# A change to a kernel

A Trainium2 kernel in raw Bass for eight cores. Each change is traced through the code before it is run; then its result is given, and at the end why.

## The inputs

From the reference program:

~~~python
D_MODEL = 1024
BATCH = 8
SEQ = 4096
DEPTH = 1
MLA_HEADS = 8
MLA_NOPE_DIM = 64
MLA_ROPE_DIM = 32
MLA_V_DIM = 64
MLA_Q_RANK = 384
MLA_KV_RANK = 256
MLA_QK_DIM = MLA_NOPE_DIM + MLA_ROPE_DIM
RET_HEADS = 4
RET_QK_DIM = 64
RET_V_DIM = 128
CHUNK = 128
Q_BLOCK = 128
MLA_WIDTH = MLA_HEADS * MLA_V_DIM
RET_WIDTH = RET_HEADS * RET_V_DIM
D_MIX = MLA_WIDTH + RET_WIDTH
IN_SPLITS = (MLA_Q_RANK, MLA_KV_RANK, MLA_ROPE_DIM,
             RET_HEADS * RET_QK_DIM, RET_HEADS * RET_QK_DIM, RET_WIDTH, RET_WIDTH)
IN_COLS = sum(IN_SPLITS)
D_FF = ((8 * D_MODEL + 3 * 256 - 1) // (3 * 256)) * 256
ROPE_BASE = 10000.0
EPS = 1e-6
kernel_name = "hybrid_mla_retention_sandwich_adaln"
def setup_inputs(seed: int = 0) -> dict:
    key = jax.random.key(seed)
    ks = jax.random.split(key, 24)
    L = DEPTH
    nrm = lambda k, shape, fan_in: jax.random.normal(k, shape, jnp.float32) * fan_in ** -0.5
    gain = lambda k, n: 1.0 + 0.05 * jax.random.normal(k, (L, n), jnp.float32)
    return {
        "x": jax.random.normal(ks[0], (BATCH, SEQ, D_MODEL), jnp.float32),
        "c": jax.random.normal(ks[1], (BATCH, D_MODEL), jnp.float32),
        "positions": (jax.random.randint(ks[2], (BATCH, 1), 0, 512, jnp.int32)
                      + jnp.arange(SEQ, dtype=jnp.int32)[None, :]),
        "w_ada": 0.5 * nrm(ks[3], (L, D_MODEL, 6 * D_MODEL), D_MODEL),
        "b_ada": 0.01 * jax.random.normal(ks[4], (L, 6 * D_MODEL), jnp.float32),
        "pre_norm_mix": gain(ks[5], D_MODEL),
        "w_in": nrm(ks[6], (L, D_MODEL, IN_COLS), D_MODEL),
        "q_a_norm": gain(ks[7], MLA_Q_RANK),
        "w_q_b": nrm(ks[8], (L, MLA_Q_RANK, MLA_HEADS * MLA_QK_DIM), MLA_Q_RANK),
        "kv_a_norm": gain(ks[9], MLA_KV_RANK),
        "w_kv_b": nrm(ks[10], (L, MLA_KV_RANK, MLA_HEADS * (MLA_NOPE_DIM + MLA_V_DIM)), MLA_KV_RANK),
        "mla_out_norm": gain(ks[11], MLA_WIDTH),
        "ret_gn_gain": gain(ks[12], RET_WIDTH),
        "w_out": nrm(ks[13], (L, D_MIX, D_MODEL), D_MIX),
        "post_norm_mix": gain(ks[14], D_MODEL),
        "pre_norm_ffn": gain(ks[15], D_MODEL),
        "w_gate": nrm(ks[16], (L, D_MODEL, D_FF), D_MODEL),
        "w_up": nrm(ks[17], (L, D_MODEL, D_FF), D_MODEL),
        "w_down": nrm(ks[18], (L, D_FF, D_MODEL), D_FF),
        "post_norm_ffn": gain(ks[19], D_MODEL),
    }
~~~

## The kernel

This version passes the check below. Parts that the changes do not touch are left out, as marked.

~~~python
import contextlib
import numpy as np
import concourse.bass as bass
import concourse.mybir as mybir
from concourse.bass_utils import run_bass_kernel_spmd
F32 = mybir.dt.float32
BF16 = mybir.dt.bfloat16
I32 = mybir.dt.int32
AF = mybir.ActivationFunctionType
ALU = mybir.AluOpType
T = 4096
D = 1024
NSB = 8
NTB = 32
DFF = 2816
NJ = 22
NZ = 2208
EPS = 1e-6
PI = float(np.pi)
TURN = 6.283185
SCALE = float(96 ** -0.5)
BASE = 16512
MAGIC = 12582912.0
GROUPS = [(0, 384), (384, 288), (672, 512), (1184, 512), (1696, 512)]
FCUTS = [(i * 512, 512) for i in range(5)] + [(2560, 256)]
ORDER = [7, 6, 5, 4, 3, 2, 1, 0]
ADA_AT = {5: 6, 8: 7, 11: 8, 14: 9, 16: 4, 18: 5, 20: 10, 22: 11}
def bcast(v, dims):
    return bass.AP(v.tensor, v.offset, [list(v.ap[0])] + [list(d) for d in dims])
def sm(m, name, i=None):
    a, n = {"gpre1": (0, 8), "gpre2": (8, 8), "qg": (16, 3), "kvg": (19, 2), "og": (21, 8), "bada": (29, 48), "dec": (77, 2), "epw": (79, 4)}[name]
    return m.smallc[:, a:a + n] if i is None else m.smallc[:, a + i:a + i + 1]
SHARED = {
# ... lines 34 to 39 left out
HOME = {n: k for k, v in SHARED.items() for n in v}
class Sig:
    def __init__(self, sem, name, known):
        self.sem, self.name, self.known = sem, name, known
        self.n = 0
        self.counts = {}
    def up(self, name, key, by):
        self.n += by
        assert (name, key) not in self.counts, (name, key)
        self.counts[name, key] = self.n
        return self.sem, by
class Port:
    def __init__(self, sig, name):
        self.sig, self.name = sig, name
    def up(self, key, by=1):
        return self.sig.up(self.name, key, by)
    def at(self, key):
        return self.sig.sem, 1 if self.sig.known is None else self.sig.known[self.name, key]
class Sigs:
    def __init__(self, nc, ctx, counts):
        self.nc, self.ctx, self.known = nc, ctx, counts
        self.sigs = {}
    def __getitem__(self, name):
        home = HOME.get(name, name)
        if home not in self.sigs:
            self.sigs[home] = Sig(self.ctx.enter_context(self.nc.semaphore(home)), home, None if self.known is None else self.known[home])
        return Port(self.sigs[home], name)
    def counts(self):
        return {k: s.counts for k, s in self.sigs.items()}
class Eng:
    def __init__(self, e):
        self.e = e
        self.passed = {}
    def wait_ge(self, sem, n):
        if self.passed.get(sem.name, 0) < n:
            self.passed[sem.name] = n
            self.e.wait_ge(sem, n)
    def matmul(self, out, lhsT, rhs, start, stop, **kw):
        return self.e.matmul(out, lhsT=lhsT, rhs=rhs, start=start, stop=stop, **kw)
    def transpose(self, out, in_, identity):
        return self.e.transpose(out=out, in_=in_, identity=identity)
    def act(self, out, in_, func, **kw):
        return self.e.activation(out=out, in_=in_, func=func, **kw)
    def tt(self, out, a, b, op):
        return self.e.tensor_tensor(out=out, in0=a, in1=b, op=op)
    def ts(self, out, a, s1, op0, s2=None, op1=None):
        if s2 is None:
            return self.e.tensor_scalar(out=out, in0=a, scalar1=s1, scalar2=None, op0=op0)
        return self.e.tensor_scalar(out=out, in0=a, scalar1=s1, scalar2=s2, op0=op0, op1=op1)
    def stt(self, out, a, s, b, op0, op1):
        return self.e.scalar_tensor_tensor(out=out, in0=a, scalar=s, in1=b, op0=op0, op1=op1)
    def cp(self, out, in_):
        return self.e.tensor_copy(out=out, in_=in_)
    def memset(self, ap, v):
        return self.e.memset(ap, v)
    def bn_stats(self, out, in_):
        return self.e.bn_stats(out=out, in_=in_)
    def bn_aggr(self, out, in_):
        return self.e.bn_aggr(out=out, in_=in_)
    def reciprocal(self, out, in_):
        return self.e.reciprocal(out=out, in_=in_)
    def dma(self, out, in_):
        return self.e.dma_start(out=out, in_=in_)
    def dmat(self, out, in_):
        return self.e.dma_start_transpose(out=out, in_=in_)
class Mem:
    def __init__(self, nc, psum):
        self.nc = nc
        self.n = 0
        self.PP = psum
        self.PS = [p[:, i * 512:(i + 1) * 512] for p in psum for i in range(2)]
        self.PB = [p.bitcast(BF16) for p in self.PS]
        K = 1024
        sb = self.sb
        self.at = 0
        c = self.small
        self.identb = c("identb", 128, BF16)
        self.trib = c("trib", 128, BF16)
        self.smallc = c("smallc", 83, F32)
        self.scb = c("scb", 8, BF16)
        self.cT, self.a1, self.sh1, self.a2, self.sh2, self.ogh = (c(n, 8, F32) for n in ("cT", "a1", "sh1", "a2", "sh2", "ogh"))
        self.mhalf, self.wk = (c(n, 4, F32) for n in ("mhalf", "wk"))
        self.quart = c("quart", 1, F32)
        self.invr = c("invr", 1, F32)
        self.xst = [c("xst", 2, F32) for i in range(2)]
        self.lst = [c("lst", 4, F32) for i in range(2)]
        self.ba = [c("ba", 8, F32) for i in range(2)]
        self.gs = [c("gs", 8, F32) for i in range(2)]
        self.yss, self.yrs = (c(n, 4, F32) for n in ("yss", "yrs"))
        self.rc = [c("rc", 4, F32) for i in range(2)]
        self.bag = [c("bag", 4, F32) for i in range(2)]
        self.st3 = [c("st3", 4, F32) for i in range(2)]
        self.xst2 = [c("xst2", 2, F32) for i in range(2)]
        assert self.at <= 2048, self.at
        self.Dm = sb("Dm", 2048, 512, F32)
        self.G1b = sb("G1b", 4096, D, F32)
        KB, VB, E, Z = 8 * K, 72 * K, 105 * K, 120 * K
        self.KT = [sb("KT", KB + t * 8 * K, 4096, BF16) for t in range(NSB)]
        self.V = [sb("V", VB + t * 4224, 2112, BF16) for t in range(NSB)]
        off = KB
        self.W1 = []
        for a, n in GROUPS:
            self.W1.append(sb("W1", off, 8 * n, BF16))
            off += 16 * n
        off = KB + 35 * K + 512
        self.hT = [sb("hT", off + i * 8 * K, 4096, BF16) for i in range(2)]
        self.wab = self.hT
        self.St = sb("St", off + 16 * K, 32 * 96, F32)
        self.waf = [sb("waf", VB + i * 16 * K, 4096, F32) for i in range(3)]
        self.wadab = sb("wadab", E, 4096, BF16)
        self.bb = sb("bb", E + 8 * K, 512, F32)
        self.gp = sb("gp", E + 10 * K, 512, F32)
        self.cqT = [sb("cqT", Z + i * 3 * K, 1536, BF16) for i in range(2)]
        self.ckT = [sb("ckT", Z + 6 * K + i * 2 * K, 1024, BF16) for i in range(2)]
        self.kpT = [sb("kpT", Z + 10 * K + i * K, 512, BF16) for i in range(2)]
        self.fC = sb("fC", Z + 12 * K, 512, F32)
        self.fS = sb("fS", Z + 14 * K, 512, F32)
        self.fN = sb("fN", Z + 16 * K, 512, F32)
        self.x = [sb("xt", Z + 18 * K + i * 4 * K, D, F32) for i in range(4)]
        self.xn = [sb("xn", Z + 34 * K + i * 2 * K, D, BF16) for i in range(6)]
        self.Ct = sb("Ct", Z + 46 * K, 32 * 48, F32)
        R = Z + 52 * K
        self.turn = sb("turn", R, 1536, F32)
        self.whole = sb("whole", R + 6 * K, 1536, F32)
        self.size = sb("size", R + 12 * K, 1536, F32)
        self.posr = sb("posr", R + 18 * K, 512, I32)
        self.posrf = sb("posrf", R + 20 * K, 512, F32)
        self.fturn = sb("fturn", R + 22 * K, 512, F32)
        self.fwhole = sb("fwhole", R + 24 * K, 512, F32)
        self.fsize = sb("fsize", R + 26 * K, 512, F32)
        self.posk = sb("posk", R + 28 * K + 256, 32, I32)
        self.posf = sb("posf", R + 28 * K + 512, 32, F32)
        self.invt = sb("invt", R + 28 * K, 48, F32)
        self.identf = sb("identf", R + 29 * K, 128, F32)
        self.trif = sb("trif", R + 29 * K + 512, 128, F32)
        self.r1 = sb("r1", R, 512, F32)
        self.r2 = sb("r2", R + 2 * K, 512, F32)
        X = VB + 24 * K
        def ring(m, name, at, ex, cols, dt, size):
            return [sb(name, at + i * size if i < m else ex + (i - m) * size, cols, dt) for i in range(4)]
        self.rqk = ring(3, "rqk", R + 4 * K, X, 512, BF16, K)
        self.sg = ring(3, "sg", R + 11 * K, X + K, 512, F32, 2 * K)
        self.cqn = ring(2, "cqn", R + 33 * K, X + 3 * K, 384, BF16, 768)
        self.ckn = ring(1, "ckn", R + 35 * K + 256, X + 3 * K + 1536, 256, BF16, 512)
        self.kpn = ring(2, "kpn", off + 28 * K + 256, X + 6 * K, 32, BF16, 64)
        self.rv = [sb("rv", R + 7 * K + i * K, 512, BF16) for i in range(4)]
        self.scm = sb("scm", R + 19 * K, 512, BF16)
        self.bd = [sb("bd", R + 20 * K + i * K, 512, BF16) for i in range(3)]
        self.rkT = [sb("rkT", R + 23 * K + i * 512, 256, BF16) for i in range(3)]
        self.Sf = sb("Sf", R + 25 * K, 256, F32)
        self.Sbf = [sb("Sbf", R + 26 * K + i * 512, 256, BF16) for i in range(2)]
# ... lines 191 to 216 left out
        self.ynb = [self.ynb2 + [y.bitcast(BF16)[:, i * 512:(i + 1) * 512] for i in range(2)] for y in self.Y]
        self.yT = [sb("yT", VB + 7 * 4224 + i * 2 * K, 1024, BF16) for i in range(2)]
        self.xt3 = [sb("xt3", KB + 56 * K + i * 4 * K, D, F32) for i in range(2)]
        self.bst = [sb("bst", R + 34 * K + i * 64, 12, F32) for i in range(2)]
        self.ybs = sb("ybs", R + 34 * K + 128, 24, F32)
        self.yba = sb("yba", R + 34 * K + 256, 8, F32)
        v = [VB + i * 4224 for i in range(8)]
        k = [KB + i * 8 * K for i in range(8)]
        self.Wg = [sb("Wg", o, 4096 if i < 5 else 2048, BF16) for i, o in enumerate((k[6], k[4], k[2], Z + 34 * K, Z + 18 * K, E + 8 * K))]
        self.Wu = [sb("Wu", o, 4096 if i < 5 else 2048, BF16) for i, o in enumerate((k[5], k[3], k[1], E, k[0], v[2]))]
# ... lines 227 to 235 left out
    def small(self, name, cols, dt):
        self.at += 32 * (-(-cols * (2 if dt == BF16 else 4) // 32))
        return self.sb(name, self.at - 32 * (-(-cols * (2 if dt == BF16 else 4) // 32)), cols, dt)
    def sb(self, name, off, cols, dt):
        self.n += 1
        assert off + cols * (2 if dt == BF16 else 4) <= 212800, (name, off)
        return self.nc.alloc_sbuf_tensor_at(f"{name}_{self.n}", [128, cols], dt, offset=BASE + off)[:, :]
    def rg(self, lst, m, tb):
        return lst[tb] if tb < 4 else lst[tb % m]
# ... lines 245 to 270 left out
    def __init__(self, banks, free):
        self.banks, self.free, self.n = banks, free, 0
    def take(self, sig, key):
        b = self.banks[self.n % len(self.banks)]
        self.n += 1
        was = []
        for x in b if isinstance(b, tuple) else (b,):
            if x in self.free:
                was.append(self.free[x])
            self.free[x] = sig, key
        return b, was
class Take:
    def __init__(self, sig, key):
        self.sig, self.key = sig, key
def short(si):
    return si >= 5
def copied(si):
    return not short(si + 1)
def qn_sig(s, pair):
    return "qn_act" if (s, pair) == (7, 0) or short(ORDER.index(s) - 1) and s < 7 else "qn"
def kg_sig(pair, t):
    return "kg_act" if pair == 0 and t % 2 == 0 else "kg_dve"
def yT_sig(si):
    return "yT_act" if short(si + 1) and si < 7 else "yT"
def score_items():
    out = []
    for si, s in enumerate(ORDER):
        for h in range(8):
            k = 4 * s
            if short(si):
                it = [((0, kb, 0),) for kb in range(k + 1)] + [((0, k + 1, 128), (384, k + 3, 384)), ((0, k + 2, 256),)]
            else:
                it = [((0, kb, 0), (512, kb + 1, 0)) for kb in range(0, k, 2)]
                it += [((0, k, 0), (512, k + 1, 128)), ((0, k + 2, 256), (256, k + 3, 384))]
            out += [(si, h, parts, n == 0, n == len(it) - 1) for n, parts in enumerate(it)]
    return out
ITEMS = score_items()
LAST = [max(i for i, x in enumerate(ITEMS) if x[0] == si) for si in range(NSB)]
LAG = 3
def cost(u):
    return {"kg": 512, "qn": 512, "qpe": 512, "oproj": 512, "opre": 1024}.get(u[0], 0)
def pieces(u, n, take):
    return [u + (c, n, take if c == 0 else None) for c in range(n)]
def outproj(si):
    def half(j, hf):
        t = Take("mixc" if copied(si) else "mix", (si, j, hf))
        return pieces(("oproj", si, j, hf), 8, t)
# ... lines 318 to 331 left out
def q_steps(s):
    n = [pieces(("qn", s, pair), 3, Take(qn_sig(s, pair), (s, pair))) for pair in range(4)]
    r = [pieces(("qpe", s, q4, sw), 3, Take("qt", (s, q4, sw))) for q4 in range(2) for sw in range(2)]
    return r[0] + r[1] + n[0] + n[1] + r[2] + r[3] + n[2] + n[3] + ([("ql", s - 1)] if s else [])
def weave(units, other):
    q = iter(other)
    out = []
    for u in units:
        out.append(u if u else next(q, None))
    return [u for u in out if u] + list(q)
# ... lines 342 to 349 left out
    def place(u):
        if u[0] == "opre":
            u = u[:-1] + (fr.take(u[-1].sig, u[-1].key),)
        elif isinstance(u[-1], Take):
            u = u[:-1] + (fr.take(u[-1].sig, u[-1].key),)
            held[u[:-3]] = u[-1][0]
        elif u[-1] is None:
            u = u[:-1] + ((held[u[:-3]], []),)
        if u[0] == "ofin":
            u += tuple(held["oproj", u[1], u[2], hf] for hf in range(2))
        p.append(u)
    def kg(pair, t):
        return pieces(("kg", pair, t), 2, Take(kg_sig(pair, t), (t, pair)))
# ... lines 363 to 446 left out
FLOADS = {1: [("u", 3), ("g", 5)], 2: [("g", 0)], 3: [("u", 0)], 4: [("g", 1)], 5: [("u", 1)], 6: [("g", 2), ("u", 5)], 7: [("u", 2), ("g", 4)]}
DLOADS = {8: 0, 10: 1, 12: 3, 14: 4, 17: 5}
LATE = {6: [("g", 3)]}
def p_banks(plan):
    z = [(s[1], s[2]) for s in plan if s[0] == "z"]
    return {k: i % 4 for i, k in enumerate(z)}, {k: z[i - 4] if i >= 4 else None for i, k in enumerate(z)}
def pe_project(pe, m, G, plan):
    PS, PB = m.PS, m.PB
# ... lines 455 to 461 left out
    for ch in range(4):
        wab = m.wab[ch % 2]
        for e in ("dve", "act", "pool"):
            pe.wait_ge(*G["wab_" + e].at(ch))
        for q in range(4):
            for k in range(8):
                x = pe.matmul(PS[7][:, ch * 4 + q:ch * 4 + q + 1], wab[:, k * 512 + q * 128:k * 512 + (q + 1) * 128], m.scb[:, k:k + 1], k == 0, k == 7)
        x.then_inc(*G["ada_full"].up(ch))
    pe_steps(pe, m, G, plan)
def pe_steps(pe, m, G, plan, banks=p_banks(p_plan())):
    PS, PB = m.PS, m.PB
    zb, zprev = banks
    for kind, *a in plan:
        if kind == "z":
            t, g = a
            sb, j = t // 4, t % 4
            hT = m.hT[sb % 2]
            n = GROUPS[g][1]
            if sb == 0:
                pe.wait_ge(*G["hT0_act"].at(0))
# ... lines 482 to 570 left out
def pe_attend(pe, m, G, plan):
    PS, PB = m.PS, m.PB
    def free(was):
        for name, key in was:
            pe.wait_ge(*G[name].at(key))
    for kind, *a in plan:
# ... lines 577 to 591 left out
        elif kind in ("qn", "qpe"):
# ... lines 593 to 605 left out
        elif kind == "S":
# ... lines 607 to 612 left out
            Q = m.Q[si % 2]
# ... lines 614 to 643 left out
        elif kind == "oproj":
            si, j, hf, c, n, (bk, was) = a
            free(was)
            pe.wait_ge(*G[yT_sig(si)].at((si, j)))
            pe.wait_ge(*G["wo"].at(15))
            x = pe.matmul(PS[bk], m.yT[j % 2][:, c * 128:(c + 1) * 128], m.Wo[c][:, hf * 512:(hf + 1) * 512], c == 0, c == 7)
            if c == 7:
                x.then_inc(*G["mix_full"].up((si, j, hf)))
        elif kind == "gu":
            n, jj, *bks = a
            g_, q = jj // 4, jj % 4
            w = 4 if g_ < 5 else 2
            h2T = m.h2T[n % 2]
            pe.wait_ge(*G["fh"].at((n, 7)))
            pe.wait_ge(*G[f"wgu{g_}_in"].at(("g" if g_ == 3 else "u", g_)))
            for nm, W, (bk, was) in (("g", m.Wg, bks[0]), ("u", m.Wu, bks[1])):
                free(was)
                for c in range(8):
                    x = pe.matmul(PS[bk], W[g_][:, c * w * 128 + q * 128:c * w * 128 + (q + 1) * 128], bcast(h2T[:, c * 128:c * 128 + 1], [[D, 4], [1, 128]]), c == 0, c == 7)
                x.then_inc(*G["gate" if nm == "g" else "up"].up((n, jj)))
        elif kind == "dn":
            n, j, *bks = a
            pe.wait_ge(*G["h1"].at((n, NJ - 1)))
            for hf, (bk, was) in enumerate(bks):
                free(was)
                for q in range(NJ):
                    pe.wait_ge(*G[f"wd{q // 8}_in"].at(("d", q // 8 * 2 + 1)))
                    x = pe.matmul(PS[bk], m.h1T[q][:, j * 128:(j + 1) * 128], m.Wd[q // 4][:, q % 4 * D + hf * 512:q % 4 * D + (hf + 1) * 512], q == 0, q == NJ - 1)
                x.then_inc(*G["down"].up((n, j, hf)))
def act_project(act, m, G, plan):
    PS, PB = m.PS, m.PB
    act.wait_ge(*G["small_in"].at("all"))
    act.act(m.scb, m.cT, AF.Silu).then_inc(*G["scb"].up(0))
    act_x(act, m, G, "xq", 0)
    act_x(act, m, G, "xq", 1)
    act_x(act, m, G, "xs", 0)
    act_x(act, m, G, "xq", 2)
    act_x(act, m, G, "xs", 1)
    act_x(act, m, G, "xq", 3)
    act_x(act, m, G, "xs", 2)
    act_x(act, m, G, "xs", 3)
    for ch in range(4):
        act.wait_ge(*G[f"ada_in{ch % 3}"].at(ch))
        if ch > 1:
            act.wait_ge(*G["ada_full"].at(ch - 2))
        act.act(m.wab[ch % 2][:, 1024:2048], m.waf[ch % 3][:, 1024:2048], AF.Copy).then_inc(*G["wab_act"].up(ch))
        if ch == 1:
            act.wait_ge(*G["turn"].at(0))
            act.act(m.size, m.turn, AF.Abs).then_inc(*G["size"].up(0))
            act.wait_ge(*G["turn"].at(1))
            act.act(m.fsize, m.fturn, AF.Abs).then_inc(*G["size"].up(1))
            act.wait_ge(*G["size"].at(1))
            act.act(m.Ct, m.size, AF.Sin, scale=-TURN, bias=m.quart)
            S4 = m.St.rearrange("p (t f) -> p t f", t=32)
            s3 = m.turn.rearrange("p (t f) -> p t f", t=32)
            act.act(S4[:, :, 0:32], s3[:, :, 0:32], AF.Sin, scale=-TURN)
            act.act(S4[:, :, 32:64], s3[:, :, 0:32], AF.Sin, scale=TURN)
            act.act(S4[:, :, 64:80], s3[:, :, 32:48], AF.Sin, scale=-TURN)
            act.act(S4[:, :, 80:96], s3[:, :, 32:48], AF.Sin, scale=TURN)
            act.act(m.fC, m.fsize, AF.Sin, scale=-TURN, bias=m.quart)
            act.act(m.fS, m.fturn, AF.Sin, scale=TURN)
            act.act(m.fN, m.fturn, AF.Sin, scale=-TURN).then_inc(*G["tables"].up(0))
    act.wait_ge(*G["a1"].at(0))
    for j in range(4):
        act.wait_ge(*G["xT_full"].at(j))
    for c in (2, 3, 6, 7):
        x = act.act(bcast(m.hT[0][:, c * 128:c * 128 + 1], [[D, 4], [1, 128]]), PB[c // 2][:, c % 2 * 512:c % 2 * 512 + 512].rearrange("p (j n) -> p j n", j=4),
                    AF.Identity, scale=m.a1[:, c:c + 1], bias=m.sh1[:, c:c + 1])
    x.then_inc(*G["hT0_act"].up(0))
    act_steps(act, m, G, plan)
def act_x(act, m, G, kind, t):
    xt, xn, st = m.x[t % 4], m.xn[t % 6], m.xst[t % 2]
    if kind == "xq":
        act.wait_ge(*G[f"x_in{t % 4}"].at(t))
        if t > 5:
            act.wait_ge(*(G["xT_full"].at(t - 6) if t < 10 else G[f"hT_in{(t - 6) // 4 % 2}"].at((t - 6) // 4 * 4 + 3)))
        if t > 1:
            act.wait_ge(*G["xn"].at(t - 2))
        act.act(xn, xt, AF.Square, scale=1.0 / 32.0, accum_out=st[:, 0:1]).then_inc(*G["xq"].up(t))
    else:
        act.wait_ge(*G["xr"].at(t))
        act.act(xn, xt, AF.Copy, scale=st[:, 1:2]).then_inc(*G["xn"].up(t))
def act_steps(act, m, G, plan, banks=p_banks(p_plan())):
    PS, PB = m.PS, m.PB
    zb = banks[0]
    for kind, *a in plan:
        if kind in ("xq", "xs"):
            act_x(act, m, G, kind, a[0])
# ... lines 732 to 749 left out
        elif kind == "n":
            t, = a
            act.wait_ge(*G["lr"].at(t))
            if t > 3:
                act.wait_ge(*G["lat_b"].at(t - 1))
            act.act(m.rg(m.cqn, 2, t), PS[zb[t, 0]][:, 0:384], AF.Copy, scale=m.lst[t % 2][:, 2:3]).then_inc(*G["cqn"].up(t))
        elif kind == "lat":
            t, = a
            sb, j = t // 4, t % 4
            act.wait_ge(*G["lat_a"].at(t))
            if t > 2:
                act.wait_ge(*G["sc_full"].at(t - 3))
            act.act(m.rkT[t % 3], PB[4][:, 0:256], AF.Copy)
            if sb > 1:
                act.wait_ge(*G[f"lat_out{sb % 2}"].at(sb - 2))
            act.act(m.ckT[sb % 2].rearrange("p (c n) -> p c n", c=2)[:, :, j * 128:(j + 1) * 128], PB[4][:, 256:512].rearrange("p (c n) -> p c n", c=2),
                    AF.Copy).then_inc(*G["lat_act"].up(t))
        elif kind == "v":
            t, = a
            j = t % 4
            act.wait_ge(*G["v_full"].at(t))
            act.act(bcast(m.V[t // 4][:, j * 528:j * 528 + 1], [[66, 8], [1, 64]]), PS[6].rearrange("p (h v) -> p h v", h=8),
                    AF.Copy).then_inc(*G["v_act"].up(t))
        elif kind == "yn":
            t, = a
# ... lines 775 to 781 left out
def act_attend(act, m, G, plan):
    PS = m.PS
    for kind, *a in plan:
        if kind in ("lat", "v", "yn"):
            act_steps(act, m, G, [(kind, *a)])
        elif kind == "kg" and kg_sig(a[0], a[1]) == "kg_act" and a[2] == 1:
            pair, t, c, n, (bk, was) = a
            act.wait_ge(*G["kg_full"].at((t, pair)))
            for e in range(2):
                h = pair * 2 + e
                x = act.act(m.KT[t][0:64, h * 512:(h + 1) * 512], PS[bk][e * 64:(e + 1) * 64, :], AF.Copy)
            x.then_inc(*G["kg_act"].up((t, pair)))
        elif kind == "qn" and qn_sig(a[0], a[1]) == "qn_act" and a[2] == 2:
# ... lines 795 to 798 left out
            for e in range(2):
                h = pair * 2 + e
                x = act.act(m.Q[ORDER.index(s) % 2][0:64, h * 512:(h + 1) * 512], PS[bk][e * 64:(e + 1) * 64, :], AF.Copy)
            x.then_inc(*G["qn_act"].up((s, pair)))
        elif kind == "E":
# ... lines 804 to 811 left out
            elif i == 4:
                act.wait_ge(*G["ro_full"].at(31))
                act.wait_ge(*G["u_full"].at(31))
            act.act(m.PT[i % 6][:, 0:n], m.PP[bks[0] // 2][:, bks[0] % 2 * 512:bks[0] % 2 * 512 + n], AF.Exp, scale=SCALE).then_inc(*G["e"].up(i))
        elif kind == "opre" and yT_sig(a[0]) == "yT_act":
            si, j, (bk, was) = a
            act.wait_ge(*G["yT_full"].at((si, j)))
            act.wait_ge(*G["mix_full"].at((si, j - 2, 1) if j > 1 else (si - 1, j + 2, 1)))
            act.act(m.yT[j % 2], m.PB[bk][:, 0:1024], AF.Copy).then_inc(*G["yT_act"].up((si, j)))
        elif kind == "fq":
            n, j = a
            i = n * 4 + j
            act.wait_ge(*G["xa_in"].at(i))
            if i > 1:
                act.wait_ge(*G[f"h2_in{i % 2}"].at(i - 2))
            act.act(m.xn2[i % 2], m.xa, AF.Square, scale=1.0 / 32.0, accum_out=m.xst2[i % 2][:, 0:1]).then_inc(*G["fq"].up(i))
        elif kind == "gu":
            n, jj, (gb, _), _ = a
            act.wait_ge(*G["gate"].at((n, jj)))
            i = n * NJ + jj
            if i > 1:
                act.wait_ge(*G["h1"].at(((i - 2) // NJ, (i - 2) % NJ)))
            act.act(m.sgt[i % 2], PS[gb], AF.Silu).then_inc(*G["sgt"].up((n, jj)))
        elif kind == "dn":
            n, j, *bks = a
            st = m.st3[j % 2]
            for hf, (bk, _) in enumerate(bks):
                act.wait_ge(*G["down"].at((n, j, hf)))
                if n or j:
                    act.wait_ge(*G["oadd"].at((n, j - 1, 1) if j else (n - 1, 3, 1)))
                act.act(m.t4[:, hf * 512:(hf + 1) * 512], PS[bk], AF.Square, scale=1.0 / 32.0, accum_out=st[:, hf:hf + 1]).then_inc(*G["dsq"].up((n, j, hf)))
def dve_project(dve, m, G, plan):
    PS, PB = m.PS, m.PB
    dve.wait_ge(*G["ident_in"].at(0))
    dve.cp(m.identb, m.identf).then_inc(*G["consts_dve"].up("identb"))
    dve.memset(m.mhalf, -0.5)
    dve.memset(m.quart, PI / 2).then_inc(*G["consts_dve"].up("scalars"))
    dve.wait_ge(*G["pos_in"].at("all"))
    dve.cp(m.trib, m.trif)
    dve.cp(m.posf, m.posk)
    dve.cp(m.posrf, m.posr).then_inc(*G["pos"].up(0))
    for ch in range(4):
        dve.wait_ge(*G[f"ada_in{ch % 3}"].at(ch))
        if ch > 1:
            dve.wait_ge(*G["ada_full"].at(ch - 2))
        dve.cp(m.wab[ch % 2][:, 0:1024], m.waf[ch % 3][:, 0:1024])
        dve.cp(m.wab[ch % 2][:, 2048:3072], m.waf[ch % 3][:, 2048:3072]).then_inc(*G["wab_dve"].up(ch))
        if ch == 0:
            dve.wait_ge(*G["pos"].at(0))
            dve.tt(m.turn.rearrange("p (t f) -> p t f", t=32), bcast(m.posf, [[1, 32], [0, 48]]), bcast(m.invt, [[0, 32], [1, 48]]), ALU.mult).then_inc(*G["ang"].up(0))
            dve.ts(m.fturn, m.posrf, m.invr, ALU.mult).then_inc(*G["ang"].up(1))
            dve.wait_ge(*G["ang"].at(0))
            dve.ts(m.whole, m.turn, MAGIC, ALU.add, -MAGIC, ALU.add).then_inc(*G["ang"].up(2))
            dve.wait_ge(*G["ang"].at(1))
            dve.ts(m.fwhole, m.fturn, MAGIC, ALU.add, -MAGIC, ALU.add).then_inc(*G["ang"].up(3))
            dve.wait_ge(*G["ang"].at(2))
            dve.tt(m.turn, m.turn, m.whole, ALU.subtract).then_inc(*G["turn"].up(0))
            dve.wait_ge(*G["ang"].at(3))
            dve.tt(m.fturn, m.fturn, m.fwhole, ALU.subtract).then_inc(*G["turn"].up(1))
    dve.wait_ge(*G["ada_full"].at(3))
    dve.tt(m.sh1, PS[7][:, 0:8], sm(m, "bada")[:, 0:8], ALU.add)
    dve.tt(m.a1, PS[7][:, 8:16], sm(m, "bada")[:, 8:16], ALU.add).then_inc(*G["a1_sum"].up(0))
    dve.wait_ge(*G["a1_sum"].at(0))
    dve.stt(m.a1, m.a1, 1.0, sm(m, "gpre1"), ALU.add, ALU.mult).then_inc(*G["a1"].up(0))
    dve.wait_ge(*G["a1"].at(0))
    dve.wait_ge(*G["xT_full"].at(3))
    for c in (0, 1, 4, 5):
        x = dve.ts(bcast(m.hT[0][:, c * 128:c * 128 + 1], [[D, 4], [1, 128]]), PB[c // 2][:, c % 2 * 512:c % 2 * 512 + 512].rearrange("p (j n) -> p j n", j=4),
                   m.a1[:, c:c + 1], ALU.mult, m.sh1[:, c:c + 1], ALU.add)
    x.then_inc(*G["hT0_dve"].up(0))
    dve.wait_ge(*G["tables"].at(0))
    dve.memset(m.Sf, 0.0).then_inc(*G["sf0"].up(0))
    dve_steps(dve, m, G, plan)
def dve_steps(dve, m, G, plan, banks=p_banks(p_plan())):
    PS, PB = m.PS, m.PB
    zb = banks[0]
    for kind, *a in plan:
        if kind == "z":
            t, g = a
            Z = PS[zb[t, g]]
            if g == 1:
                dve.wait_ge(*G["sq"].at((t, 1)))
                dve.wait_ge(*G["tables"].at(0))
                if t > 0:
                    dve.wait_ge(*G["kpn"].at(t - 1))
                zk = Z[:, 256:288]
                dve.tt(m.kp1.rearrange("p (a f) -> p a f", a=2), zk.rearrange("p (a f) -> p a f", a=2),
                       bcast(m.Ct[:, t * 48 + 32:t * 48 + 33], [[0, 2], [1, 16]]), ALU.mult)
                dve.tt(m.kp2.rearrange("p (a f) -> p a f", a=2), bass.AP(zk.tensor, zk.offset + 16, [list(zk.ap[0]), [-16, 2], [1, 16]]),
# ... lines 901 to 936 left out
        elif kind == "lat":
# ... lines 938 to 946 left out
            for e in range(2):
                dve.cp(b4[e * 64:(e + 1) * 64, :, e * 128:(e + 1) * 128], p4[e * 64:(e + 1) * 64])
            if sb > 1:
                dve.wait_ge(*G[f"lat_out{sb % 2}"].at(sb - 2))
            dve.cp(m.cqT[sb % 2].rearrange("p (c n) -> p c n", c=3)[:, :, j * 128:(j + 1) * 128], PB[5][:, 256:640].rearrange("p (c n) -> p c n", c=3))
            dve.cp(m.kpT[sb % 2][0:32, j * 128:(j + 1) * 128], PB[5][0:32, 640:768]).then_inc(*G["lat_dve"].up(t))
        elif kind == "ra":
            t, = a
# ... lines 955 to 997 left out
def dve_attend(dve, m, G, plan):
    PS, PB = m.PS, m.PB
    for kind, *a in plan:
        if kind in ("lat", "v", "ra", "rb", "gs", "ada"):
            dve_steps(dve, m, G, [(kind, *a)])
        elif kind == "kg" and kg_sig(a[0], a[1]) == "kg_dve" and a[2] == 1:
            pair, t, c, n, (bk, was) = a
            dve.wait_ge(*G["kg_full"].at((t, pair)))
            for e in range(2):
                h = pair * 2 + e
                x = dve.cp(m.KT[t][0:64, h * 512:(h + 1) * 512], PS[bk][e * 64:(e + 1) * 64, :])
            x.then_inc(*G["kg_dve"].up((t, pair)))
        elif kind == "qpe" and a[3] == 2:
# ... lines 1011 to 1018 left out
        elif kind == "qn" and qn_sig(a[0], a[1]) == "qn" and a[2] == 2:
# ... lines 1020 to 1023 left out
            for e in range(2):
                h = pair * 2 + e
                x = dve.cp(m.Q[ORDER.index(s) % 2][0:64, h * 512:(h + 1) * 512], PS[bk][e * 64:(e + 1) * 64, :])
            x.then_inc(*G["qn"].up((s, pair)))
        elif kind == "PV" and ITEMS[a[0]][4]:
# ... lines 1029 to 1045 left out
        elif kind == "ystat":
            si, = a
            Y = m.Y[si % 2]
# ... lines 1049 to 1074 left out
        elif kind == "opre" and yT_sig(a[0]) == "yT":
# ... lines 1076 to 1079 left out
            elif si == 0:
                dve.wait_ge(*G["pv"].at(LAST[0]))
            dve.cp(m.yT[j % 2], PB[bk][:, 0:1024]).then_inc(*G["yT"].up((si, j)))
        elif kind == "oproj" and a[3] == 7:
            si, j, hf, c, n, (bk, was) = a
# ... lines 1085 to 1088 left out
            if copied(si):
                if j or si:
                    dve.wait_ge(*G["x1a"].at((si, j - 1, hf) if j else (si - 1, 3, hf)))
                else:
                    dve.wait_ge(*G["wo"].at(15))
                dve.cp(m.mixt[hf], PS[bk]).then_inc(*G["mixc"].up((si, j, hf)))
                dve.wait_ge(*G["mixc"].at((si, j, hf)))
            dve.bn_stats(bst[:, hf * 6:(hf + 1) * 6], m.mixt[hf] if copied(si) else PS[bk]).then_inc(*G["bst"].up((si, j, hf)))
# ... lines 1097 to 1109 left out
            n, j = a
            i = n * 4 + j
            dve.wait_ge(*G["fr"].at(i))
            dve.ts(m.xn2[i % 2], m.xa, m.xst2[i % 2][:, 1:2], ALU.mult).then_inc(*G["xn2"].up(i))
        elif kind == "fh":
            n, c = a
            h2T = m.h2T[n % 2]
            for j in range(4):
                dve.wait_ge(*G[f"h2_in{j % 2}"].at(n * 4 + j))
            v = bcast(h2T[:, c * 128:c * 128 + 1], [[D, 4], [1, 128]])
            dve.ts(v, v, m.a2[:, c:c + 1], ALU.mult, m.sh2[:, c:c + 1], ALU.add).then_inc(*G["fh"].up((n, c)))
        elif kind == "gu":
            n, jj, _, (ub, _) = a
            dve.wait_ge(*G["sgt"].at((n, jj)))
            dve.wait_ge(*G["up"].at((n, jj)))
            if n > 0:
                dve.wait_ge(*G["down"].at((n - 1, 3, 1)))
            dve.tt(m.h1T[jj], PS[ub], m.sgt[(n * NJ + jj) % 2], ALU.mult).then_inc(*G["h1"].up((n, jj)))
        elif kind == "dn":
            n, j, *bks = a
            dve.wait_ge(*G["dr"].at((n, j)))
            dve.wait_ge(*G["g2b_in"].at(0))
            for hf, (bk, _) in enumerate(bks):
                hs = slice(hf * 512, (hf + 1) * 512)
                dve.stt(m.t4[:, hs], PS[bk], m.st3[j % 2][:, 2:3], m.G2b[:, hs], ALU.mult, ALU.mult).then_inc(*G["dt"].up((n, j, hf)))
def pool_project(pool, m, G, dr, plan):
    def rstd(o, i, n, sig, key):
        pool.ts(o, i, EPS, ALU.add, 1.0, ALU.mult).then_inc(*G[sig + "_eps"].up(key))
        pool.wait_ge(*G[sig + "_eps"].at(key))
        pool.tt(o, o, m.mhalf[:, 0:n], ALU.pow).then_inc(*G[sig].up(key))
    def x_rstd(t):
        pool.wait_ge(*G["xq"].at(t))
        rstd(m.xst[t % 2][:, 1:2], m.xst[t % 2][:, 0:1], 1, "xr", t)
    def w1_load(g):
        a, n = GROUPS[g]
        for hf in range(2):
            pool.dma(m.W1[g][:, hf * 4 * n:(hf + 1) * 4 * n], bass.AP(dr["w1"].tensor, a * D + hf * 512 * n, [[4 * n, 128], [1, 4 * n]])).then_inc(
                *G[f"w1_in{g}"].up(g if hf else (g, "half"), 16))
    pool.wait_ge(*G["consts_dve"].at("scalars"))
    for t in range(4):
        x_rstd(t)
    for ch in range(4):
        pool.wait_ge(*G[f"ada_in{ch % 3}"].at(ch))
        if ch > 1:
            pool.wait_ge(*G["ada_full"].at(ch - 2))
        pool.cp(m.wab[ch % 2][:, 3072:4096], m.waf[ch % 3][:, 3072:4096]).then_inc(*G["wab_pool"].up(ch))
        if ch == 0:
            w1_load(0)
            w1_load(1)
        elif ch == 1:
            w1_load(2)
        elif ch == 2:
            w1_load(3)
            w1_load(4)
    pool.wait_ge(*G["tables"].at(0))
    for b in m.bd:
        pool.memset(b, 0.0)
    pool.memset(m.Sbf[0], 0.0).then_inc(*G["consts_pool"].up("bd"))
    pool.wait_ge(*G["consts_pool"].at("bd"))
    pool.wait_ge(*G["wk_in"].at("all"))
    for c in range(2):
        x = pool.ts(m.Wv[:, c * 512:(c + 1) * 512], m.Wvf[:, c * 512:(c + 1) * 512], sm(m, "kvg", c), ALU.mult, 0.0, ALU.add)
    x.then_inc(*G["wv"].up(0))
    pool.ts(m.ogh[:, 0:4], sm(m, "og")[:, 0:4], 1.0, ALU.mult, 0.0, ALU.add)
    pool.ts(m.ogh[:, 4:8], sm(m, "og")[:, 4:8], 0.5, ALU.mult, 0.0, ALU.add).then_inc(*G["consts_pool"].up("S"))
    pool_steps(pool, m, G, dr, plan)
def pool_steps(pool, m, G, dr, plan):
    def rstd(o, i, n, sig, key):
        pool.ts(o, i, EPS, ALU.add, 1.0, ALU.mult).then_inc(*G[sig + "_eps"].up(key))
        pool.wait_ge(*G[sig + "_eps"].at(key))
        pool.tt(o, o, m.mhalf[:, 0:n], ALU.pow).then_inc(*G[sig].up(key))
    for kind, *a in plan:
        if kind == "xq":
            t, = a
            pool.wait_ge(*G["xq"].at(t))
            rstd(m.xst[t % 2][:, 1:2], m.xst[t % 2][:, 0:1], 1, "xr", t)
        elif kind == "z" and a[1] == 1:
            t = a[0]
            lst = m.lst[t % 2]
            pool.wait_ge(*G["sq"].at((t, 1)))
            if t > 1:
                pool.wait_ge(*G["cqn"].at(t - 2))
            rstd(lst[:, 2:4], lst[:, 0:2], 2, "lr", t)
            pool.wait_ge(*G["kp"].at(t))
            if t > 3:
                pool.wait_ge(*G["lat_b"].at(t - 2))
            pool.tt(m.rg(m.kpn, 2, t), m.kp1, m.kp2, ALU.add).then_inc(*G["kpn"].up(t))
        elif kind == "z" and a[1] == 2:
            t = a[0]
            pool.wait_ge(*G["rr"].at(t))
            if t > 3:
                pool.wait_ge(*G["u_full"].at(t - 3))
            pool.tt(m.rg(m.rqk, 3, t), m.r1, m.r2, ALU.add).then_inc(*G["rqk"].up(t))
        elif kind == "ra":
            t, = a
            pool.wait_ge(*G["sf"].at(t))
            if t > 0:
                pool.wait_ge(*G["ro_full"].at(t - 1))
            pool.cp(m.Sbf[(t + 1) % 2], m.Sf).then_inc(*G["sbf"].up(t))
        elif kind == "rb":
            t, = a
# ... lines 1211 to 1226 left out
        elif kind == "n" and a[0] + 1 in ADA_AT:
            ch = ADA_AT[a[0] + 1]
            pool.wait_ge(*G["ada_full"].at(([3] + list(ADA_AT.values()))[list(ADA_AT.values()).index(ch)]))
            pool.dma(m.wadab, dr["w_ada"][ch]).then_inc(*G["wadab_in"].up(ch, 16))
        elif kind == "bws":
            i, = a
# ... lines 1233 to 1304 left out
                pool.wait_ge(*G["qp"].at((0, 1)))
                pool.wait_ge(*G["qn_full"].at((0, 3)))
                pool.wait_ge(*G["qp_out1"].at(0))
            elif (w, g) in (("d", 0), ("d", 1)):
                pool.wait_ge(*G["mix_full"].at((7, 3, 1)))
            elif (w, g) == ("d", 3):
                pool.wait_ge(*G["yT_full"].at((7, 3)))
            elif (w, g) == ("d", 4):
                pool.wait_ge(*G["x1_out0"].at((7, 2)))
                pool.wait_ge(*G["x1_out1"].at((7, 3)))
            else:
                pool.wait_ge(*G["pv"].at(LAST[{("g", 0): 1, ("u", 0): 2, ("g", 1): 3, ("u", 1): 4, ("g", 2): 5, ("u", 5): 5, ("u", 2): 6, ("g", 4): 6, ("u", 4): 7, ("d", 2): 7}[w, g]]))
            n = 4 if g < 5 else 2
            dst = {"g": m.Wg, "u": m.Wu, "d": m.Wd}[w][g]
            pool.dma(dst, bass.AP(dr["w" + w].tensor, g * 512 * D, [[n * D, 128], [1, n * D]])).then_inc(*G[f"wd{g // 2}_in" if w == "d" else f"wgu{g}_in"].up((w, g), 16))
        elif kind == "fq":
            n, j = a
            i = n * 4 + j
            st = m.xst2[i % 2]
            pool.wait_ge(*G["fq"].at(i))
            pool.ts(st[:, 1:2], st[:, 0:1], EPS, ALU.add, 1.0, ALU.mult).then_inc(*G["fr_eps"].up(i))
            pool.wait_ge(*G["fr_eps"].at(i))
            pool.tt(st[:, 1:2], st[:, 1:2], m.mhalf[:, 0:1], ALU.pow).then_inc(*G["fr"].up(i))
        elif kind == "dn":
            n, j, *_ = a
            st = m.st3[j % 2]
            pool.wait_ge(*G["dsq"].at((n, j, 1)))
            pool.tt(st[:, 2:3], st[:, 0:1], st[:, 1:2], ALU.add).then_inc(*G["dr_sum"].up((n, j)))
            pool.wait_ge(*G["dr_sum"].at((n, j)))
            pool.ts(st[:, 2:3], st[:, 2:3], EPS, ALU.add, 1.0, ALU.mult).then_inc(*G["dr_eps"].up((n, j)))
            pool.wait_ge(*G["dr_eps"].at((n, j)))
            pool.tt(st[:, 2:3], st[:, 2:3], m.mhalf[:, 0:1], ALU.pow).then_inc(*G["dr"].up((n, j)))
            xb = m.xb[j % 2]
            pool.wait_ge(*G[f"xb_in{j % 2}"].at((n, j)))
            for hf in range(2):
                hs = slice(hf * 512, (hf + 1) * 512)
                pool.wait_ge(*G["dt"].at((n, j, hf)))
                pool.tt(xb[:, hs], xb[:, hs], m.t4[:, hs], ALU.add).then_inc(*G["oadd"].up((n, j, hf)))
def sp_project(sp, m, G, dr, plan):
    def load_x(t):
        sp.dma(m.x[t % 4], dr["x"][t * 128:(t + 1) * 128, :]).then_inc(*G[f"x_in{t % 4}"].up(t, 16))
    def load_ada(ch):
        sp.dma(m.waf[ch % 3], dr["w_ada"][ch]).then_inc(*G[f"ada_in{ch % 3}"].up(ch, 16))
    sp.dma(m.cT, dr["cT"]).then_inc(*G["small_in"].up("cT", 16))
    sp.dma(m.smallc, dr["smallc"]).then_inc(*G["small_in"].up("all", 16))
    sp.dma(m.identf, dr["ident"]).then_inc(*G["ident_in"].up(0, 16))
    for t in range(4):
        load_x(t)
    load_ada(0)
    sp.dma(m.posk, dr["posT"]).then_inc(*G["pos_in"].up("posk", 16))
    sp.dma(m.posr, bass.AP(dr["pos"].tensor, 0, [[512, 8], [0, 16], [1, 512]])).then_inc(*G["pos_in"].up("posr", 16))
    sp.dma(m.invt, bass.AP(dr["invt"].tensor, 0, [[0, 128], [1, 48]])).then_inc(*G["pos_in"].up("invt", 16))
    sp.dma(m.invr, dr["invr"]).then_inc(*G["pos_in"].up("invr", 16))
    sp.dma(m.trif, dr["tri"]).then_inc(*G["pos_in"].up("all", 16))
    load_ada(1)
    load_ada(2)
    sp.dma(m.Dm, dr["dmask"]).then_inc(*G["wk_in"].up("dm", 16))
    sp.dma(m.wk, dr["wkc"]).then_inc(*G["wk_in"].up("wk", 16))
    for e in ("dve", "act", "pool"):
        sp.wait_ge(*G["wab_" + e].at(0))
    load_ada(3)
    sp.wait_ge(*G["xn"].at(3))
    sp.dma(m.Wvf.rearrange("p (c n) -> p c n", c=2), dr["wkv"][:, 512:1024].rearrange("(c p) n -> p c n", p=128)).then_inc(*G["wk_in"].up("all", 16))
    for t in range(3):
        load_x(t + 4)
    sp.wait_ge(*G["wv"].at(0))
    load_x(7)
    sp_steps(sp, m, G, dr, plan)
def sp_steps(sp, m, G, dr, plan):
    for kind, *a in plan:
        if kind == "xs":
            t, = a
            sb, j = t // 4, t % 4
            sp.wait_ge(*G["xn"].at(t))
            sp.wait_ge(*G["z_full"].at((4 * (sb - 2) + 3, 4)) if sb > 1 else G["ada_full"].at(3))
            sp.dmat(m.hT[sb % 2][:, j * D:(j + 1) * D].rearrange("p (c n) -> p c n", c=8), m.xn[t % 6]).then_inc(*G[f"hT_in{sb % 2}"].up(t, 16))
            if t + 4 < NTB:
                sp.dma(m.x[t % 4], dr["x"][(t + 4) * 128:(t + 5) * 128, :]).then_inc(*G[f"x_in{t % 4}"].up(t + 4, 16))
        elif kind == "lat" and a[0] % 4 == 3:
            sb = a[0] // 4
            i = sb % 2
            sp.wait_ge(*G["lat_act"].at(a[0]))
            sp.wait_ge(*G["lat_dve"].at(a[0]))
            sp.dma(dr["ckT"][sb], m.ckT[i]).then_inc(*G[f"lat_out{i}"].up((sb, "ck"), 16))
            sp.dma(dr["cqT"][sb], m.cqT[i]).then_inc(*G[f"lat_out{i}"].up((sb, "cq"), 16))
            sp.dma(dr["kpT"][:, sb * 512:(sb + 1) * 512], m.kpT[i][0:32, :]).then_inc(*G[f"lat_out{i}"].up(sb, 16))
        elif kind == "yn":
            t, = a
            sp.wait_ge(*G["ym"].at(t))
            sp.dma(dr["yg"][t * 128:(t + 1) * 128, :], m.yo[t % 2]).then_inc(*G[f"yg_out{t % 2}"].up(t, 16))
        elif kind == "n" and ADA_AT.get(a[0] + 1) in (4, 5, 10, 11):
            ch = ADA_AT[a[0] + 1]
            hf = ch % 2
            if ch != 4:
                sp.wait_ge(*G["g_ready"].at({5: 4, 10: 5, 11: 10}[ch]))
            if ch == 11:
                sp.wait_ge(*G["g2_out"].at(10))
            nm = "gpost1" if ch < 6 else "gpost2"
            sp.dma(m.gp, bass.AP(dr[nm].tensor, hf * 512, [[0, 128], [1, 512]])).then_inc(*G["bb_in"].up((ch, "gp"), 16))
            sp.dma(m.bb, bass.AP(dr["b_ada"].tensor, ch * 512, [[0, 128], [1, 512]])).then_inc(*G["bb_in"].up(ch, 16))
        elif kind == "sg" and ADA_AT.get(a[0]) in (10, 11):
            ch = ADA_AT[a[0]]
            hf = ch % 2
# ... lines 1408 to 1521 left out
def sp_load_xb(sp, m, G, dr, n, j):
    tb = ORDER[n] * 4 + j
    if n or j > 1:
        sp.wait_ge(*G[f"stored{j % 2}"].at((n, j - 2) if j > 1 else (n - 1, j + 2)))
    else:
        sp.wait_ge(*G["x1_out1"].at((7, 3)))
        sp.wait_ge(*G["pv"].at(LAST[7]))
    sp.dma(m.xb[j % 2], dr["x1"][tb * 128:(tb + 1) * 128, :]).then_inc(*G[f"xb_in{j % 2}"].up((n, j), 16))
def build(counts):
    nc = bass.Bass("TRN2", target_bir_lowering=False)
    dr = {}
    def DI(name, shape, dt=F32):
        dr[name] = nc.dram_tensor(name, shape, dt, kind="ExternalInput").ap()
# ... lines 1535 to 1537 left out
    DI("posT", [128, 32], I32)
    DI("w_ada", [12, 128, 4096])
    DI("b_ada", [1, 6 * D])
    DI("gpost1", [1, D])
# ... lines 1542 to 1556 left out
    dr["out"] = nc.dram_tensor("out", [T, D], F32, kind="ExternalOutput").ap()
    dr["x1"] = nc.dram_tensor("x1_scr", [T, D], F32).ap()
    dr["g2"] = nc.dram_tensor("g2_scr", [128, D], F32).ap()
    dr["yg"] = nc.dram_tensor("yg_scr", [T, 512], BF16).ap()
    dr["cqT"] = nc.dram_tensor("cq_scr", [NSB, 128, 3 * 512], BF16).ap()
    dr["ckT"] = nc.dram_tensor("ck_scr", [NSB, 128, 2 * 512], BF16).ap()
    dr["kpT"] = nc.dram_tensor("kp_scr", [32, T], BF16).ap()
    dr["tab"] = nc.dram_tensor("tab_scr", [3, 128, 512], F32).ap()
    with contextlib.ExitStack() as ctx:
        psum = [ctx.enter_context(nc.psum_tensor(f"banks{i}", [128, 1024], F32))[:, :] for i in range(4)]
        G = Sigs(nc, ctx, counts)
# ... lines 1568 to 1572 left out
            def _(e):
                pe = Eng(e)
                pe_project(pe, m, G, pplan)
                pe_attend(pe, m, G, aplan)
            @block.scalar
            def _(e):
                act = Eng(e)
                act_project(act, m, G, pplan)
                act_attend(act, m, G, aplan)
            @block.vector
            def _(e):
                dve = Eng(e)
                dve_project(dve, m, G, pplan)
                dve_attend(dve, m, G, aplan)
            @block.gpsimd
            def _(e):
                pool = Eng(e)
                pool_project(pool, m, G, dr, pplan)
                pool_attend(pool, m, G, dr, aplan)
            @block.sync
            def _(e):
                sp = Eng(e)
                sp_project(sp, m, G, dr, pplan)
                sp_attend(sp, m, G, dr, aplan)
    return nc, G.counts()
def build_nc():
    counts = build(None)[1]
    return build(counts)[0]
def _consts():
# ... lines 1602 to 1620 left out
    invr = (np.tile(inv_m, 8) / (2 * np.pi))[:, None].astype(f)
    return dict(ident=ident, tri=tri, dmask=dm.reshape(128, 512).astype(f), wkc=wkc.astype(f), invt=invt, invr=invr), epw.astype(f), dec.astype(f)
def _colmajor(v, n):
    return np.ascontiguousarray(np.asarray(v, np.float32).reshape(n, 128).T)
def _blocks(w, rows, cuts):
    out = []
    for a, n in cuts:
        for r in range(0, w.shape[0], rows):
            out.append(w[r:r + rows, a:a + n].reshape(rows // 128, 128, n).transpose(1, 0, 2).reshape(-1))
    return np.ascontiguousarray(np.concatenate(out))
def _prep_shared(inp):
# ... lines 1632 to 1650 left out
    sh = dict(
        w_ada=_blocks(np.asarray(inp["w_ada"], f)[0], D, [(i * 512, 512) for i in range(12)]).reshape(12, 128, 4096),
        b_ada=np.ascontiguousarray(bada[None, :]),
        smallc=np.ascontiguousarray(smallc),
        gpost1=np.ascontiguousarray(np.asarray(inp["post_norm_mix"], f)[0][None, :]),
        gpost2=np.ascontiguousarray(np.asarray(inp["post_norm_ffn"], f)[0][None, :]),
        w1=_blocks(w_in, 512, GROUPS)[None], wq=wq, wkv=wkv,
        wout=np.ascontiguousarray(np.asarray(inp["w_out"], f)[0]),
        wg=_blocks(np.asarray(inp["w_gate"], f)[0], D, FCUTS)[None],
# ... lines 1660 to 1678 left out
_NC = None
def kernel(**inputs):
    global _NC
    if _NC is None:
        _NC = build_nc()
    maps = make_in_maps(inputs, list(range(8)))
    res = run_bass_kernel_spmd(_NC, maps, core_ids=list(range(8)))
    return np.stack([np.asarray(r["out"], np.float32) for r in res.results], axis=0)
~~~

## The check

Each version is built for the chip and then run in the instruction-level simulator with its race detector on. The run must end, and the outputs must be finite and agree with the reference within bounds. A version can fail by a data race, a semaphore race, a deadlock, NaN or inf, wrong values, a read of memory that it has not written, or a refusal by the build. The simulator fills memory that was never written with NaN and refuses most reads of bytes that still belong to an earlier tile.

## Change 1, to the kernel above

~~~diff
--- before.py
+++ after.py
@@ -145,7 +145,7 @@
         self.hT = [sb("hT", off + i * 8 * K, 4096, BF16) for i in range(2)]
         self.wab = self.hT
         self.St = sb("St", off + 16 * K, 32 * 96, F32)
-        self.waf = [sb("waf", VB + i * 16 * K, 4096, F32) for i in range(3)]
+        self.waf = [sb("waf", o, 4096, F32) for o in (VB, VB + 16 * K, VB + 32 * K, KB + 16 * GROUPS[3][0])]
         self.wadab = sb("wadab", E, 4096, BF16)
         self.bb = sb("bb", E + 8 * K, 512, F32)
         self.gp = sb("gp", E + 10 * K, 512, F32)
@@ -683,10 +683,10 @@
     act_x(act, m, G, "xs", 2)
     act_x(act, m, G, "xs", 3)
     for ch in range(4):
-        act.wait_ge(*G[f"ada_in{ch % 3}"].at(ch))
+        act.wait_ge(*G[f"ada_in{ch}"].at(ch))
         if ch > 1:
             act.wait_ge(*G["ada_full"].at(ch - 2))
-        act.act(m.wab[ch % 2][:, 1024:2048], m.waf[ch % 3][:, 1024:2048], AF.Copy).then_inc(*G["wab_act"].up(ch))
+        act.act(m.wab[ch % 2][:, 1024:2048], m.waf[ch][:, 1024:2048], AF.Copy).then_inc(*G["wab_act"].up(ch))
         if ch == 1:
             act.wait_ge(*G["turn"].at(0))
             act.act(m.size, m.turn, AF.Abs).then_inc(*G["size"].up(0))
@@ -851,11 +851,11 @@
     dve.cp(m.posf, m.posk)
     dve.cp(m.posrf, m.posr).then_inc(*G["pos"].up(0))
     for ch in range(4):
-        dve.wait_ge(*G[f"ada_in{ch % 3}"].at(ch))
+        dve.wait_ge(*G[f"ada_in{ch}"].at(ch))
         if ch > 1:
             dve.wait_ge(*G["ada_full"].at(ch - 2))
-        dve.cp(m.wab[ch % 2][:, 0:1024], m.waf[ch % 3][:, 0:1024])
-        dve.cp(m.wab[ch % 2][:, 2048:3072], m.waf[ch % 3][:, 2048:3072]).then_inc(*G["wab_dve"].up(ch))
+        dve.cp(m.wab[ch % 2][:, 0:1024], m.waf[ch][:, 0:1024])
+        dve.cp(m.wab[ch % 2][:, 2048:3072], m.waf[ch][:, 2048:3072]).then_inc(*G["wab_dve"].up(ch))
         if ch == 0:
             dve.wait_ge(*G["pos"].at(0))
             dve.tt(m.turn.rearrange("p (t f) -> p t f", t=32), bcast(m.posf, [[1, 32], [0, 48]]), bcast(m.invt, [[0, 32], [1, 48]]), ALU.mult).then_inc(*G["ang"].up(0))
@@ -1149,16 +1149,18 @@
     for t in range(4):
         x_rstd(t)
     for ch in range(4):
-        pool.wait_ge(*G[f"ada_in{ch % 3}"].at(ch))
+        pool.wait_ge(*G[f"ada_in{ch}"].at(ch))
         if ch > 1:
             pool.wait_ge(*G["ada_full"].at(ch - 2))
-        pool.cp(m.wab[ch % 2][:, 3072:4096], m.waf[ch % 3][:, 3072:4096]).then_inc(*G["wab_pool"].up(ch))
-        if ch == 0:
+        pool.cp(m.wab[ch % 2][:, 3072:4096], m.waf[ch][:, 3072:4096]).then_inc(*G["wab_pool"].up(ch))
+        if ch == 1:
             w1_load(0)
             w1_load(1)
-        elif ch == 1:
+        elif ch == 2:
             w1_load(2)
-        elif ch == 2:
+        elif ch == 3:
+            for e in ("dve", "act"):
+                pool.wait_ge(*G["wab_" + e].at(3))
             w1_load(3)
             w1_load(4)
     pool.wait_ge(*G["tables"].at(0))
@@ -1344,7 +1346,7 @@
     def load_x(t):
         sp.dma(m.x[t % 4], dr["x"][t * 128:(t + 1) * 128, :]).then_inc(*G[f"x_in{t % 4}"].up(t, 16))
     def load_ada(ch):
-        sp.dma(m.waf[ch % 3], dr["w_ada"][ch]).then_inc(*G[f"ada_in{ch % 3}"].up(ch, 16))
+        sp.dma(m.waf[ch], dr["w_ada"][ch]).then_inc(*G[f"ada_in{ch}"].up(ch, 16))
     sp.dma(m.cT, dr["cT"]).then_inc(*G["small_in"].up("cT", 16))
     sp.dma(m.smallc, dr["smallc"]).then_inc(*G["small_in"].up("all", 16))
     sp.dma(m.identf, dr["ident"]).then_inc(*G["ident_in"].up(0, 16))
@@ -1358,11 +1360,9 @@
     sp.dma(m.trif, dr["tri"]).then_inc(*G["pos_in"].up("all", 16))
     load_ada(1)
     load_ada(2)
+    load_ada(3)
     sp.dma(m.Dm, dr["dmask"]).then_inc(*G["wk_in"].up("dm", 16))
     sp.dma(m.wk, dr["wkc"]).then_inc(*G["wk_in"].up("wk", 16))
-    for e in ("dve", "act", "pool"):
-        sp.wait_ge(*G["wab_" + e].at(0))
-    load_ada(3)
     sp.wait_ge(*G["xn"].at(3))
     sp.dma(m.Wvf.rearrange("p (c n) -> p c n", c=2), dr["wkv"][:, 512:1024].rearrange("(c p) n -> p c n", p=128)).then_inc(*G["wk_in"].up("all", 16))
     for t in range(3):
~~~

### Trace

1. The diff, hunk by hunk.
 - Mem: `waf` grows from three slots to four. The new slot is at `KB + 16 * GROUPS[3][0]`.
 - `act_project`, `dve_project`: the wait becomes `ada_in{ch}`, the source `waf[ch]`.
 - `pool_project`: the same renames. Loads of W1[0], W1[1] move from ch 0 to ch 1, W1[2] from ch 1 to ch 2, W1[3] and W1[4] from ch 2 to ch 3, after waits on `wab_dve` and `wab_act` at 3.
 - `load_ada` in `sp_project`: `waf[ch]`, `ada_in{ch}`.
 - `sp_project` body: `load_ada(3)` moves up. The three waits on `wab_*` at 0 go.

2. Address of the new slot. `GROUPS[3][0]` = 1184, so it starts at KB + 18944. A slot is 4096 fp32 = 16384 bytes, so it ends at KB + 35328. W1 offsets advance by 16n: W1[0] at KB, W1[1] at KB + 6144, W1[2] at KB + 10752, W1[3] at KB + 18944, W1[4] at KB + 27136, ending KB + 35328. So waf[3] lies exactly on W1[3] and W1[4]. `hT`/`wab` start at KB + 36352, clear by 1024 bytes. In columns, W1[3] covers waf[3] columns 0 to 2047 and W1[4] covers 2048 to 4095. The other slots keep their addresses. The top of SBUF does not move.

3. Does anything else use these bytes at the start, now that the load is issued early? Printed tenants are KT and the FFN weights, all later. Lines 191 to 216, which place `Wvf`, `Wv` and others, are left out. In the earlier version W1[3] was written there after only the ch 2 waits, so an early tenant in those lines cannot be shown from the printed code. No fault is shown.

4. Names and counts. `ada_in0` to `ada_in3` each get one `up(ch, 16)` with key ch; each reader waits `.at(ch)` = 16 if the semaphore is not shared. Earlier, `ada_in0` served ch 0 and 3 at 16 and 32. `ada_in3` is a new name. The SHARED table is left out (lines 34 to 39); a name missing from it gets a semaphore of its own. Whether the total stays inside what a kernel may use cannot be formed. One more semaphore is small growth.

5. The removed waits on SP. They guarded ch 3 over waf[0]; that reuse is gone, each slot being loaded once. What else followed them? The `Wvf` load and `load_x(4..6)` follow `xn.at(3)`, whose ACT chain comes after xs 0 to 3, so x[0] to x[2] have been read. `load_x(7)` waits `wv.at(0)`, which fits `Wvf` lying on x[3]; its line is unseen. `Dm` and `wk` were already issued ahead of the waits. `wk_in` is still waited for only at its total, key "all". This closes on `sp.wait_ge(*G["xn"].at(3))`.

6. Can the later W1 loads deadlock? Pool at ch 3 waits `ada_full.at(1)`, copies, then waits `wab_dve.at(3)` and `wab_act.at(3)`. DVE at ch 3 needs `ada_in3` and `ada_full.at(1)`. ACT at ch 1 also needs `turn`, made by DVE in ch 0 with no Pool input beyond earlier copies. PE needs `wab_pool` for ch 0 and 1, which Pool has issued by then. No cycle appears: the first W1 consumers are in `pe_steps`, after all four chunks.

7. Writes over waf[3]. The readers of ch 3 are:
 - ACT, columns 1024:2048, signalling `wab_act` 3;
 - DVE, columns 0:1024 and 2048:3072, with the increment on the second copy, `wab_dve` 3;
 - Pool, columns 3072:4096, signalling `wab_pool` 3.
 The writers are four Pool DMAs: W1[3] halves on columns 0:1024 and 1024:2048, W1[4] halves on 2048:3072 and 3072:4096. The first three are covered by `for e in ("dve", "act")` at 3, the DVE engine finishing its first copy before the second. The WAW against the ada DMA is covered by `ada_in3` on all three engines.

8. Question: what orders the fourth DMA, W1[4] hf 1, after Pool's own read of columns 3072:4096? The lines are `pool.cp(m.wab[ch % 2][:, 3072:4096], m.waf[ch][:, 3072:4096]).then_inc(*G["wab_pool"].up(ch))`, the two waits, then `w1_load(3)` and `w1_load(4)`. Pool never waits for `wab_pool` at 3. Do the two waits imply it? No: DVE and ACT copies of ch 3 start from `ada_in3` and `ada_full.at(1)`, not from Pool's ch 3 copy, and may finish first. Does PE give it? PE waits `wab_pool` at 3, but Pool does not wait for `ada_full.at(3)` here. Only issue order is left.

9. Is Pool's issue order enough? The Trainium skill's GPSIMD page states that consecutive Pool instructions are no barrier between the Q7 cores: each core goes on when its own share is done, and completion gates only what waits on the instruction's semaphore. The descriptors of a Pool DMA are generated by a pair of those cores, while the write covers all 128 partitions on DMA engines. So nothing shown here makes the DMA wait until cores 2 to 7 have read their partitions of waf[3]. The kernel follows this rule in `rstd`, where Pool waits for its own `_eps`, and at `pool.wait_ge(*G["consts_pool"].at("bd"))`; the old SP guard also listed "pool". The writer here is an asynchronous DMA, not a compute instruction. In actual time, two or three DMAs and their descriptor generation precede it, so values would usually come out right; the pair of accesses stays unordered.

10. Remaining places. At ch 1 and 2, W1[0] to W1[2] end at KB + 18944, below waf[3]: no overlap. PE's use of W1[3] and W1[4] is gated in left-out lines by signals with unchanged names; `w1_in{g}` keys are unchanged. The slots at VB lose the ch 3 tenant and gain none. Operands keep their shapes and dtypes.

11. Weighing. Deadlock, space and semaphore counts close. The one fault is step 8: Pool's copy from waf[3] columns 3072:4096 against its own DMA into W1[4]'s second half, with no completion wait. It depends on no unlucky values, only on the detector treating a DMA as asynchronous to its issuing engine, as the self-waits suggest. If program order on Pool is counted as ordering for a DMA, the version would pass. The forecast is a data race.

Verdict before the run: it fails with a data race (chance of passing: 33 in 100).

### Result

The version failed with a data race.

~~~text
RaceCondition: Single-core race (core 0)
WRITE(W1_55_97) without proper synchronization with prior op READ(waf_62_104) which is Pool instruction #22, but this WRITE is only synchronized with Pool instructions through #14. The current op is SDMA packets on SWDGE queue 0 (qPoolDynamic) engines 0,1,2,3,4,5,6,7,8,9,10,11,12,13,14,15 (#9 on engine 0).
Prior Instruction I-22590 :  PL TensorCopy out=[dt.bfloat16@hT_57_99_set+3072:[[4096, 128], [1, 1024]]] in=[dt.float32@waf_62_104_set+3072:[[4096, 128], [1, 1024]]]  update:S[wab_pool]++1
Current Instruction I-22596 :  PL DMACopy out=[dt.bfloat16@W1_55_97_set+2048:[[4096, 128], [1, 2048]]] in=[dt.float32@w1_set+1998848:[[2048, 128], [1, 2048]]] queue=qPoolDynamic mode=Copy oob_is_err=True cce_op=AluOpType.bypass single_packet=False ant_dge_precooked=False  update:S[w1_in4]+=16
~~~

## Trying a fix

Step 8 already found this fault. The message names Pool instruction #22, the TensorCopy reading waf_62_104 from column 3072 that raises wab_pool, against the second DMACopy of w1_load(4), raising w1_in4; that write is synchronized with Pool only through #14, so wab_pool at 3 must be waited for.

~~~diff
--- before.py
+++ after.py
@@ -1160,5 +1160,5 @@
             w1_load(2)
         elif ch == 3:
-            for e in ("dve", "act"):
+            for e in ("dve", "act", "pool"):
                 pool.wait_ge(*G["wab_" + e].at(3))
             w1_load(3)
~~~

Pool now holds all four DMAs of w1_load(3) and w1_load(4) until each reader of waf[3] has signalled, its own copy included. That copy is issued before the wait, so no deadlock arises, and no semaphore or byte is added. The remaining risk is a second fault that the first hid: an early tenant of the new slot in left-out lines, or a removed SP wait that a left-out reader relied on. Chance of passing: 82 in 100.

The patched version passed the check.

The run confirms that the added wait closes the race and that no second fault hid behind it in the simulator; it was not run on a chip. The patch cures the fault. It also holds the first three DMAs, which do not touch columns 3072:4096, giving up their overlap with Pool's copy. "must be waited for" is too strong: `ada_full` at 3 would order the write too, since PE waits for `wab_pool` at 3.

## Why change 1 failed

The rule comes from the message and the Trainium skill's GPSIMD page: completion gates only what waits on the instruction's semaphore, not the next Pool instruction. Before the change Pool's W1 loads went to bytes that no `waf` slot held, and SP's guard before reusing waf[0] listed all three engines. Whether a chip is exposed too is not shown; the three DMAs issued in between should make any window narrow.

The trace in hindsight. The forecast of a data race was right. Step 8 decided it, by asking what orders the fourth DMA after Pool's own copy; step 9 supplied the rule, and step 7 had the other three DMAs correctly covered by the DVE and ACT waits. The result settles step 11's doubt: Pool program order does not count as ordering for a Pool DMA after Pool's own compute, such as this copy. The pass of the patched version, which keeps the slot and the renamed `ada_in{ch}`, answers the doubts of steps 3 and 4 for the simulator; those rested on left-out lines.

To carry over. When a change places a buffer over the target of a DMA, list every engine that reads it, and include the engine that issues the DMA: a Pool copy's read before a Pool DMA into the same bytes needs a wait on that read's own semaphore or on a later count that proves the read complete, or an explicit drain.
